# Two-block mixer: delta rule, memory attention, gated MLP, stick-breaking and band attention

A Trainium2 kernel in Tile, and a series of changes to it. Each change is traced through the code, then its result is given.

`emit` runs two blocks over 512 tokens of width 2048, with operands split into a high and a low F32R part so that `mm3` forms each product from three matmuls. `Weights` streams weight tiles through the sync queue and splits them ahead of use, while `Flow` interleaves generator tasks between the matmuls to fix the order on the tensor engine. The first block covers memory attention, a chunked delta rule and a gated MLP; the second covers stick-breaking and band attention. In `stick_breaking`, the partition is the key and the column the query: logits stay in PSUM, negated softplus sums are accumulated onto them, and `Exp` turns the result into weights. The framework orders every read and write of a tile by tracked dependencies, and slots come from pools by tag.

## The inputs

The reference program's inputs, by name, type and shape:

~~~text
x: float32 [1, 512, 2048]
mem: float32 [1, 256, 2048]
ln_g: float32 [1, 2048]
w_in: float32 [1, 2048, 6672]
gmlp_ln_g: float32 [1, 512]
gmlp_ln_b: float32 [1, 512]
gmlp_ws: float32 [1, 4, 128, 128]
gmlp_bs: float32 [1, 4, 128]
conv_w: float32 [1, 4, 3072]
dn_a_log: float32 [1, 8]
dn_dt_bias: float32 [1, 8]
dn_norm_g: float32 [1, 128]
mem_norm_g: float32 [1, 2048]
w_mem_kv: float32 [1, 2048, 1024]
w_out: float32 [1, 2048, 2048]
final_g: float32 [2048]
norm_g_2: float32 [1, 2048]
w_in_2: float32 [1, 2048, 8192]
q_norm_g_2: float32 [1, 128]
k_norm_g_2: float32 [1, 128]
rel_bias_2: float32 [1, 8, 320]
w_out_2: float32 [1, 2048, 2048]
~~~

## The kernel

This version passes the check below. Parts that the changes do not touch are left out, as marked.

~~~python
import math
import numpy as np
import concourse.bass as bass
import concourse.tile as tile
from concourse import mybir
F32 = mybir.dt.float32
F32R = mybir.dt.float32r
AF = mybir.ActivationFunctionType
ALU = mybir.AluOpType
AX = mybir.AxisListType
P = 128
S = 512
D = 2048
KT = D // P
TB = S // P
M = 256
MB = M // P
EPS = 1e-6
HD = 128
SCALE = HD ** -0.5
C_GU, C_GV, C_GZ, C_DQ, C_DK, C_DV, C_DZ = 0, 512, 1024, 1536, 2560, 3584, 4608
C_AB, C_CQ, C_CZ = 5632, 5648, 6160
NB = 2
# ... lines 24 to 31 left out
B_SQ, B_SK, B_SV, B_SG, B_CQ, B_CK, B_CV, B_CG = (1024 * _i for _i in range(8))
# ... lines 33 to 35 left out
    def __init__(self, gen, ready):
        self.gen, self.ready, self.done = gen, ready, False
class Flow:
    def __init__(self):
        self.t, self.tasks, self.at = 0.0, [], {}
    def spawn(self, gen, delay=0.0):
        t = Task(gen, self.t + delay)
        self.tasks.append(t)
        return t
    def _step(self, task):
        try:
            pe, delay = next(task.gen)
            self.t += pe
            task.ready = self.t + delay
        except StopIteration:
            task.done = True
            self.tasks.remove(task)
    def main(self, ns):
        self.t += ns
        for task in list(self.tasks):
            if task.ready <= self.t:
                self._step(task)
    def join(self, *tasks):
        while not all(t.done for t in tasks):
            ready = [t for t in self.tasks if t.ready <= self.t]
            if ready:
                for t in ready:
                    self._step(t)
            else:
                self.t = min(t.ready for t in self.tasks)
    def mark(self, key, delay):
        self.at[key] = self.t + delay
    def after(self, *keys):
        while not all(k in self.at and self.t >= self.at[k] for k in keys):
            yield 0.0, 200.0
def split(nc, hi, lo, src, scale=None, lo_engine=None):
    e = lo_engine or nc.vector
    if scale is None:
        nc.scalar.copy(hi, src)
        e.tensor_tensor(lo, src, hi.bitcast(F32), op=ALU.subtract)
    else:
        nc.scalar.activation(hi, src, AF.Copy, scale=scale)
        e.scalar_tensor_tensor(lo, src, scale, hi.bitcast(F32), op0=ALU.mult, op1=ALU.subtract)
class Weights:
    def __init__(self, nc, raw, hl, ahead):
        self.nc, self.raw, self.hl, self.ahead = nc, raw, hl, ahead
        self.src, self.done, self.made, self.count = [], {}, 0, 0
    def add(self, ap):
        self.src.append(ap)
    def prep(self, upto):
        nc = self.nc
        while self.made < min(upto, len(self.src)):
            i = self.made
            r = self.raw.tile([P, 1024], F32, name=f"wr{i}", tag="wr")
            nc.sync.dma_start(r, self.src[i])
            hi = self.hl.tile([P, 1024], F32R, name=f"wh{i}", tag="wh")
            lo = self.hl.tile([P, 1024], F32R, name=f"wl{i}", tag="wl")
            nc.scalar.copy(hi, r)
            e = nc.gpsimd if i > 16 and i % 2 else nc.vector
            e.tensor_tensor(lo, r, hi.bitcast(F32), op=ALU.subtract)
            self.done[i] = (hi, lo)
            self.made += 1
    def next(self):
        i = self.count
        self.count += 1
        self.prep(i + 1 + self.ahead)
        return self.done.pop(i)
def emit(tc, I, O, dbg=None):
    nc = tc.nc
    from contextlib import ExitStack
    with ExitStack() as st:
        c = Ctx()
        c.nc, c.tc, c.dbg, c.flow = nc, tc, dbg or {}, Flow()
        c.const = st.enter_context(tc.tile_pool(name="const", bufs=1))
        c.act = st.enter_context(tc.tile_pool(name="act", bufs=1))
        raw = st.enter_context(tc.tile_pool(name="wraw", bufs=3))
        hl = st.enter_context(tc.tile_pool(name="whl", bufs=4))
        c.ps = st.enter_context(tc.tile_pool(name="ps", bufs=2, space=bass.MemoryType.PSUM))
        c.dram = st.enter_context(tc.tile_pool(name="dram", bufs=2, space=bass.MemoryType.DRAM))
        c.w = Weights(nc, raw, hl, 2)
        for name in ("w_mem", "w_1f", "w_1v", "w_1g", "w_1o", "w_2", "w_2o"):
            for i in range(I[name].shape[0]):
                c.w.add(I[name][i])
        c.Ah = [c.act.tile([P, S], F32R, name=f"Ah{k}") for k in range(KT)]
        c.Al = [c.act.tile([P, S], F32R, name=f"Al{k}") for k in range(KT)]
        c.Mt = c.act.tile([P, KT, S], F32, name="Mt")
        c.M = [c.Mt[:, k] for k in range(KT)]
        with tc.manual_schedule(engines={mybir.EngineType.PE}):
            constants(c, I)
            first_block(c, I)
            second_block(c, I, O)
def dump(c, name, ap, idx=None):
    if name in c.dbg:
        dst = c.dbg[name] if idx is None else c.dbg[name][idx]
        c.nc.scalar.dma_start(dst, ap)
def pool(c, name, bufs):
    return c.tc.tile_pool(name=name, bufs=bufs, reuse_waits="tile")
def ptile(c, tag, name):
    return c.ps.tile([P, 512], F32, name=name, tag=tag)
def constants(c, I):
    nc, p = c.nc, c.const
    c.cols = p.tile([P, 4, KT], F32, name="cols")
    nc.scalar.dma_start(c.cols, I["gcols"])
    c.ident = p.tile([P, P], F32, name="ident")
    nc.gpsimd.dma_start(c.ident, I["consts"][:, 0])
    c.ones = p.tile([P, 1], F32, name="ones")
    nc.gpsimd.memset(c.ones, 1.0)
    c.neg_half = p.tile([P, 16], F32, name="neg_half")
    nc.gpsimd.memset(c.neg_half, -0.5)
    c.row = p.tile([P, S], F32, name="row")
    c.rx = p.tile([P, TB], F32, name="rx")
    c.rI = p.tile([P, P], F32R, name="rI")
    nc.gpsimd.tensor_copy(c.rI, c.ident)
def chunk_constants(c, I, p):
    nc = c.nc
    c.c1 = p
    c.mi = p.tile([P, 64], F32, name="mi")
    c.rM1 = p.tile([P, P], F32R, name="rM1")
    c.fold = p.tile([P, 16], F32, name="fold")
def rsqrt_small(c, out, in_, eps):
    nc = c.nc
    n = 1
    for d in in_.shape[1:]:
        n *= d
    nc.vector.tensor_scalar(out, in_, eps, None, op0=ALU.add)
    h = c.neg_half[:, :n]
    if len(out.shape) == 3:
        h = h.rearrange("p (a b) -> p a b", a=out.shape[1])
    nc.gpsimd.tensor_tensor(out, out, h, op=ALU.pow)
def split_col(c, p, name, col, n):
    nc = c.nc
    t = p.tile([P, 2, n], F32R, name=name, tag="colsplit", bufs=2)
    nc.vector.tensor_copy(t[:, 0], col)
    nc.vector.tensor_tensor(t[:, 1], col, t[:, 0].bitcast(F32), op=ALU.subtract)
    return t
def row_of(c, out, t, n):
    nc = c.nc
    for b in range(n):
        for i in range(2):
            nc.tensor.matmul(out[:, b * P:(b + 1) * P], lhsT=t[:, i, b:b + 1].to_broadcast([P, P]), rhs=c.rI,
                             start=(i == 0), stop=(i == 1))
def mm3(nc, out, lhs, rhs, start, stop, **kw):
    nc.tensor.matmul(out, lhsT=lhs[0], rhs=rhs[0], start=start, stop=False, **kw)
    nc.tensor.matmul(out, lhsT=lhs[0], rhs=rhs[1], start=False, stop=False, **kw)
    nc.tensor.matmul(out, lhsT=lhs[1], rhs=rhs[0], start=False, stop=stop, **kw)
def cut(pair, sl):
    return pair[0][:, sl], pair[1][:, sl]
def split_tiles(c, p, tag, name, src, n=S, scale=None, bufs=None):
    hi = p.tile([P, n], F32R, name=name + "h", tag=tag + "h", bufs=bufs)
    lo = p.tile([P, n], F32R, name=name + "l", tag=tag + "l", bufs=bufs)
    if len(src.shape) == 3:
        split(c.nc, *(t.rearrange("p (b t) -> p b t", b=src.shape[1]) for t in (hi, lo)), src, scale=scale)
    else:
        split(c.nc, hi, lo, src, scale=scale)
    return hi, lo
def feature(c, rhs_h=None, rhs_l=None, n=S, q=None, after=None):
    rhs_h, rhs_l = rhs_h or c.Ah, rhs_l or c.Al
    q = ptile(c, "m", f"f{c.w.count}") if q is None else q
    for half in range(2):
        wh, wl = c.w.next()
        for kk in range(8):
            k = half * 8 + kk
            mm3(c.nc, q, cut((wh, wl), slice(kk * 128, kk * 128 + 128)), (rhs_h[k], rhs_l[k]), k == 0, k == KT - 1)
            if after:
                after(k)
            c.flow.main(3 * n / 2.4 + 10)
    return q
TAGS = [["x", "x", "m", "m"], ["sc", "sc", "o", "o"]]
# ... lines 204 to 206 left out
    def run(ws, j0):
        for b in range(blocks):
            for n, w in enumerate(ws):
                for kk in range(2):
                    k = 2 * (j0 + n) + kk
                    mm3(c.nc, q[b], cut((lhs_h[k], lhs_l[k]), slice(b * P, b * P + P)),
                        cut(w, slice(kk * 512, kk * 512 + 512)), k == 0, k == KT - 1)
                    c.flow.main(650)
            if each and j0 + len(ws) == 8:
                each(b, q[b])
# ... lines 217 to 225 left out
def first_block(c, I):
    nc, tc, flow = c.nc, c.tc, c.flow
    c.kd = c.dram.tile([P, 4, M], F32, name="kmem", tag="kmem", bufs=1)
    c.vd = c.dram.tile([P, MB, 512], F32, name="vmem", tag="vmem", bufs=1)
    with pool(c, "c1", 1) as c1:
        chunk_constants(c, I, c1)
        with pool(c, "mem", 1) as p:
            memory(c, I, p)
        delta(c, I)
    c.nga = 2
    with pool(c, "gm", 2) as p:
        gates(c, I, p)
# ... lines 238 to 260 left out
def memory(c, I, p):
    nc, flow = c.nc, c.flow
    mh = [p.tile([P, M], F32R, name=f"mh{k}") for k in range(KT)]
    ml = [p.tile([P, M], F32R, name=f"ml{k}") for k in range(KT)]
    raw = lambda k: c.M[8 + k // 2][:, (k % 2) * M:(k % 2) * M + M]
    for g in range(8):
# ... lines 267 to 269 left out
        for k in (2 * g, 2 * g + 1):
            split(nc, mh[k], ml[k], raw(k), scale=c.cols[:, 0, k:k + 1])
    c.w.prep(3)
    nc.sync.dma_start(c.mi, I["consts"][:, 5, 0:64])
    nc.sync.dma_start(c.fold, I["consts"][:, 9, 0:16])
    ab = decay_weights(c, I, p)
    acc = p.tile([P, S], F32, name="macc")
    rs = p.tile([P, MB], F32, name="mrs")
    row = p.tile([P, M], F32, name="mrow_s")
    def stats():
        for g in range(8):
            t = p.tile([P, S], F32, name=f"msq{g}", tag="sq", bufs=4)
            nc.scalar.activation(t, c.M[8 + g], AF.Square, scale=D ** -0.5)
            nc.gpsimd.tensor_copy(acc, t) if g == 0 else nc.gpsimd.tensor_tensor(acc, acc, t, op=ALU.add)
            yield 0, 800
        nc.gpsimd.tensor_tensor(acc[:, 0:M], acc[:, 0:M], acc[:, M:], op=ALU.add)
        yield 0, 10000
        q = ptile(c, "x", "mss")
        for b in range(MB):
            nc.tensor.matmul(q[:, b:b + 1], lhsT=acc[:, b * P:(b + 1) * P], rhs=c.ones, start=True, stop=True)
        rsqrt_small(c, rs, q[:, 0:MB], EPS)
        t = split_col(c, p, "mcs", rs, MB)
# ... lines 292 to 306 left out
    def each(b, q):
        if b == 0:
            flow.join(st)
            for i in range(4):
                t = p.tile([P, M], F32, name=f"mk{i}", tag="mk", bufs=2)
                nc.vector.tensor_tensor(t, qs[i], row, op=ALU.mult)
                nc.sync.dma_start(c.kd[:, i], t)
                dump(c, "mk", t, i)
        t = p.tile([P, 512], F32, name=f"mv{b}", tag="mv", bufs=2)
        nc.vector.tensor_scalar(t, q, rs[:, b:b + 1], None, op0=ALU.mult)
        nc.sync.dma_start(c.vd[:, b], t)
# ... lines 318 to 320 left out
def token_norm(c, I, p):
    nc, flow = c.nc, c.flow
    acc = p.tile([P, S], F32, name="xacc")
    for k in range(KT):
        while c.w.made < (5 + k if k < 8 else 13 + (k - 8) // 2):
            yield 0, 200
        nc.sync.dma_start(c.M[k], I["xT"][:, k])
        split(nc, c.Ah[k], c.Al[k], c.M[k], scale=c.cols[:, 1, k:k + 1])
        t = p.tile([P, S], F32, name=f"xsq{k}", tag="sq", bufs=4)
        nc.scalar.activation(t, c.M[k], AF.Square, scale=D ** -0.5)
        nc.gpsimd.tensor_copy(acc, t) if k == 0 else nc.gpsimd.tensor_tensor(acc, acc, t, op=ALU.add)
    flow.mark("x", 0)
    yield 0, 5000
    q = ptile(c, "x", "xss")
    for b in range(TB):
        nc.tensor.matmul(q[:, b:b + 1], lhsT=acc[:, b * P:(b + 1) * P], rhs=c.ones, start=True, stop=True)
    rsqrt_small(c, c.rx, q[:, 0:TB], EPS)
    t = split_col(c, p, "xcs", c.rx, TB)
# ... lines 339 to 343 left out
def decay_weights(c, I, p):
    nc = c.nc
    w = p.tile([P, KT, 32], F32, name="abw")
    nc.gpsimd.memset(w, 0.0)
    nc.sync.dma_start(w[:, :, 0:16], I["w_ab"])
    nc.gpsimd.tensor_tensor(w[:, :, 0:16], w[:, :, 0:16], c.cols[:, 1].unsqueeze(2).to_broadcast([P, KT, 16]), op=ALU.mult)
    return w
def decay_projection(c, w, norm):
    nc = c.nc
    q = ptile(c, "m", "ab")
    for i in range(4):
        for g in range(4):
            k = 4 * i + g
            nc.tensor.matmul(q[g * 32:g * 32 + 32], lhsT=w[:, k], rhs=c.M[k], start=(i == 0), stop=(i == 3), tile_position=(0, g * 32))
        c.flow.main(900)
    c.flow.join(norm)
    c.ab = c.M[0]
    nc.vector.tensor_tensor(c.ab, q, c.row, op=ALU.mult)
NT = 3
def decay(c, I):
    nc = c.nc
    q = ptile(c, "x", "abT")
    for b in range(TB):
        nc.tensor.matmul(q[:, b * 16:(b + 1) * 16], lhsT=c.ab[:, b * P:(b + 1) * P], rhs=c.fold, start=True, stop=True)
    q3 = q[:, 0:TB * 16].rearrange("p (b f) -> p b f", b=TB)
    n = [P, TB, 8]
    small = c.M[1][:, 0:8 * TB * 8].rearrange("p (a b f) -> p a b f", a=8, b=TB)
    cc = c.Mt[:, 2:4].rearrange("p a (b i) -> p (a b) i", b=4)[:, 0:5]
    nc.sync.dma_start(cc[:, 0:4], I["consts"][:, 1:5])
    nc.sync.dma_start(cc[:, 4], I["consts"][:, 8])
    nc.gpsimd.tensor_copy(c.rM1, cc[:, 1])
    a, e, u, d, ru, l, g = (small[:, i] for i in range(7))
    rows = small[:, 7, 0:2]
    nc.sync.dma_start(rows, I["ab_rows"].partition_broadcast(P))
    nc.vector.tensor_tensor(a, q3[:, :, 0:8], rows[:, 0:1].to_broadcast(n), op=ALU.add)
    c.beta = c.c1.tile(n, F32, name="beta")
    nc.scalar.activation(c.beta, q3[:, :, 8:16], AF.Sigmoid)
    nc.scalar.activation(e, a, AF.Abs)
    nc.scalar.activation(e, e, AF.Exp, scale=-1.0)
    nc.vector.tensor_scalar(u, e, 1.0, None, op0=ALU.add)
    nc.vector.tensor_scalar(d, u, -1.0, None, op0=ALU.add)
    nc.vector.tensor_tensor(d, e, d, op=ALU.subtract)
# ... lines 386 to 395 left out
    c.gh = c.c1.tile(n, F32R, name="gh")
    c.gl = c.c1.tile(n, F32R, name="gl")
    nc.vector.tensor_copy(c.gh, g)
    nc.vector.tensor_tensor(c.gl, g, c.gh.bitcast(F32), op=ALU.subtract)
    c.convw = c.c1.tile([P, 24, 4], F32, name="convw")
    nc.sync.dma_start(c.convw, I["convw"])
    c.dng = c.c1.tile([P, 1], F32, name="dng")
# ... lines 403 to 406 left out
    for i in range(5):
        nc.tensor.matmul(q4[:, i], lhsT=cc[:, i], rhs=g, start=True, stop=True)
    c.eg = c.c1.tile([P, 5, TB, 8], F32, name="eg")
    nc.scalar.activation(c.eg, q4, AF.Exp)
    c.flow.mark("decay", 0)
    yield 450, 0
def delta_decays(c, s):
    nc, p = c.nc, s.p
    yield from c.flow.after("decay")
    s.E = []
    n4 = [P, TB, 64]
    mi = c.mi.unsqueeze(1).to_broadcast(n4)
    for j in range(NB):
        h = s.hb + j
        Gh = p.tile(n4, F32R, name=f"Gh{h}", tag="Gh", bufs=1)
        Gl = p.tile(n4, F32R, name=f"Gl{h}", tag="Gl", bufs=1)
        nc.gpsimd.tensor_tensor(Gh, mi, c.gh.bitcast(F32)[:, :, h:h + 1].to_broadcast(n4), op=ALU.mult)
        nc.gpsimd.tensor_tensor(Gl, mi, c.gl.bitcast(F32)[:, :, h:h + 1].to_broadcast(n4), op=ALU.mult)
        yield 0, 5000
        q = ptile(c, "x", f"df{h}")
        q4 = q[:, 0:256].rearrange("p (b i) -> p b i", b=TB)
        nc.tensor.matmul(q4, lhsT=c.rM1, rhs=Gh, start=True, stop=False)
        nc.tensor.matmul(q4, lhsT=c.rM1, rhs=Gl, start=False, stop=True)
        e = p.tile(n4, F32, name=f"E{h}", tag="E", bufs=3)
        nc.scalar.activation(e, q4, AF.Exp)
        nc.gpsimd.tensor_tensor(e, e, mi, op=ALU.mult)
        s.E.append(e)
        yield 250, 1500
    c.flow.mark(("E", s.hb), 1000)
def chunks(t):
    return t.rearrange("p (b a i) -> p b a i", b=TB, a=2)
def conv(c, p, t, y, out):
    nc = c.nc
    q = scaled_feature(c, p)
    nc.scalar.activation(y, q, AF.Copy, scale=c.convw[:, t, 3:4])
    for s in (1, 2, 3):
        nc.vector.scalar_tensor_tensor(y[:, s:], q[:, :S - s], c.convw[:, t, 3 - s:4 - s], y[:, s:],
                                       op0=ALU.mult, op1=ALU.add)
    nc.scalar.activation(out, chunks(y) if len(out.shape) == 4 else y, AF.Silu)
def delta_features(c, s, tasks):
    nc, p, flow, hb = c.nc, s.p, c.flow, s.hb
    s.KQ = []
    s.AI = p.tile([P, 2, NB, TB, 64], F32, name=f"AI{hb}", tag="AI")
    s.sc = p.tile([P, 7, NB, TB], F32, name=f"sc{hb}", tag="scal")
    for j in range(NB):
        kq = p.tile([P, TB, 4, 64], F32, name=f"kq{hb + j}", tag="kq", bufs=2 * NB)
        s.KQ.append(kq)
        k = c.M[12 + (hb + j) % 4]
        conv(c, p, 8 + hb + j, k, k)
        nc.scalar.copy(kq[:, :, ::3], chunks(k))
        flow.mark(("k", hb + j), CONV)
    tasks.append(flow.spawn(delta_keys(c, s)))
    for j in range(NB):
        h, kq = hb + j, s.KQ[j]
        conv(c, p, h, c.M[4 + h], kq[:, :, 1:3])
        nc.scalar.activation(chunks(c.M[4 + h]), kq[:, :, 2:0:-1], AF.Square, scale=math.sqrt(EPS * HD))
        flow.mark(("q", h), CONVQ)
    s.V = []
    for j in range(NB):
        h = hb + j
        v = p.tile([P, S], F32, name=f"v{h}", tag="t", bufs=NT)
        conv(c, p, 16 + h, v, v)
        dump(c, "vc", v, h)
        s.V.append(v)
        flow.mark(("v", h), CONV)
        if j == 0:
            tasks.append(flow.spawn(delta_queries(c, s)))
def delta_keys(c, s):
    nc, p, flow, hb = c.nc, s.p, c.flow, s.hb
    AI, sc = s.AI, s.sc
    s.KD = []
    yield from flow.after(("E", hb))
    for j in range(NB):
        h, kq = hb + j, s.KQ[j]
        yield from flow.after(("k", h))
        q = ptile(c, "x", f"kT{h}")
        for b in range(TB):
            nc.tensor.transpose(q[:, b * P:(b + 1) * P], c.M[12 + h % 4][:, b * P:(b + 1) * P], c.ident)
        ss, rk, nk, sA, Qn, kds = (sc[:, i, j] for i in range(6))
        junk = p.tile([P, P], F32, name=f"jk{h}", tag="r")
        for b in range(TB):
            nc.scalar.activation(junk, q[:, b * P:(b + 1) * P], AF.Square, accum_out=ss[:, b:b + 1])
        nc.vector.tensor_scalar(ss, ss, EPS, None, op0=ALU.add)
        nc.gpsimd.tensor_tensor(rk, ss, c.neg_half[:, 0:TB], op=ALU.pow)
        bt = c.beta[:, :, h]
        nc.vector.tensor_tensor(kds, rk, c.eg[:, 1, :, h], op=ALU.mult)
# ... lines 493 to 495 left out
        kd = p.tile([P, TB, P], F32, name=f"kd{h}", tag="kd", bufs=2 * NB)
        nn = [P, TB, P]
        nc.vector.tensor_tensor(kd, q.rearrange("p (b d) -> p b d", b=TB), kds.unsqueeze(2).to_broadcast(nn), op=ALU.mult)
        s.KD.append(kd)
        n4 = [P, TB, 64]
        for m, f in enumerate((sA, rk)):
            nc.gpsimd.tensor_tensor(AI[:, m, j], s.E[j], f.unsqueeze(2).to_broadcast(n4), op=ALU.mult)
        yield 900, 0
        pair_products(c, s, j, 0, "kk")
        yield 500, 0
    NU = NB * TB
    AI3 = AI[:, 0].rearrange("p h t i -> p (h t) i")
    d1 = c.dram.tile([4, NU, 32, 32], F32, name=f"d1_{hb}", tag="d1")
    d2 = c.dram.tile([4, NU, 32, 32], F32, name=f"d2_{hb}", tag="d2")
    quarters = [(u, slice(u * 32, u * 32 + 32), slice(u % 2 * 32, u % 2 * 32 + 32)) for u in range(4)]
    for u, pr, co in quarters:
        nc.sync.dma_start(d1[u].rearrange("u j i -> j u i"), AI3[pr, :, co])
    A = c.Mt[0:4 * NU, 0:2].rearrange("p a (j i) -> p (a j) i", i=32)
    X = c.Mt[0:4 * NU, 2:4].rearrange("p a (j i) -> p (a j) i", i=32)
    tmp = p.tile([4 * NU, 512], F32, name=f"it{hb}", tag="it", bufs=1)
    nc.sync.dma_start(A, d1.rearrange("a u j i -> (a u) j i"))
    nc.gpsimd.memset(X, 0.0)
    nc.gpsimd.memset(X.rearrange("p a b -> p (a b)")[:, ::33], 1.0)
    DA, DX = (bass.AP(t.tensor, t.offset, [t.ap[0], [16 * 33, 2], [32, 16], [1, 16]]) for t in (A, X))
    for j in range(15):
        n = [4 * NU, 2, j + 1, 15 - j]
        t = tmp[:, 0:2 * (j + 1) * (15 - j)].rearrange("p (a m i) -> p a m i", a=2, m=j + 1)
        nc.vector.tensor_tensor(t, DA[:, :, j:j + 1, j + 1:].to_broadcast(n), DX[:, :, 0:j + 1, j:j + 1].to_broadcast(n), op=ALU.mult)
        nc.vector.tensor_tensor(DX[:, :, 0:j + 1, j + 1:], DX[:, :, 0:j + 1, j + 1:], t, op=ALU.subtract)
    U, V = X[:, 0:16, 16:], A[:, 16:, 0:16]
    for m in range(0, 16, 2):
        n = [4 * NU, 2, 16, 16 - m]
        t = tmp[:, 0:32 * (16 - m)].rearrange("p (m i j) -> p m i j", m=2, i=16)
        nc.vector.tensor_tensor(t, X[:, m:m + 2, m:16].unsqueeze(2).to_broadcast(n),
                                A[:, m:16, 16:].rearrange("p j i -> p i j").unsqueeze(1).to_broadcast(n), op=ALU.mult)
        nc.vector.tensor_reduce(V[:, m:m + 2], t, axis=AX.X, op=ALU.add, negate=True)
    for i in range(0, 16, 2):
        n = [4 * NU, 16, 2, i + 2]
        t = tmp[:, 0:32 * (i + 2)].rearrange("p (m i j) -> p m i j", m=16, i=2)
        nc.vector.tensor_tensor(t, V[:, :, 0:i + 2].unsqueeze(2).to_broadcast(n),
                                X[:, 16:18 + i, 16 + i:18 + i].rearrange("p j i -> p i j").unsqueeze(1).to_broadcast(n), op=ALU.mult)
        nc.vector.tensor_reduce(U[:, :, i:i + 2], t, axis=AX.X, op=ALU.add)
    nc.sync.dma_start(d2.rearrange("a u j i -> (a u) j i"), X)
    s.TT = p.tile([P, NB, TB, 64], F32, name=f"TT{hb}", tag="TT")
    T3 = s.TT.rearrange("p h t i -> p (h t) i")
    nc.gpsimd.memset(s.TT, 0.0)
    for u, pr, co in quarters:
        nc.sync.dma_start(T3[pr, :, co], d2[u].rearrange("u j i -> j u i"))
    TU = p.tile([P, NU, 32], F32, name=f"TU{hb}", tag="TU", bufs=1)
    nc.vector.transpose(TU, T3[:, :, 0:32])
    yield 0, INV
    W = p.tile([P, NU, 32], F32, name=f"iw{hb}", tag="iw", bufs=1)
    q = ptile(c, "x", f"i1_{hb}")[:, 0:NU * 32].rearrange("p (u i) -> p u i", u=NU)
    halves = [(slice(a * 64, a * 64 + 32), slice(a * 64 + 32, a * 64 + 64)) for a in range(2)]
    for a, (lo, hi) in enumerate(halves):
        for u in range(NU):
            nc.tensor.matmul(q[hi, u], lhsT=AI3[lo, u, 32:64], rhs=TU[lo, u], start=True, stop=True,
                             tile_position=(a * 64, a * 64 + 32))
    for lo, hi in halves:
        nc.vector.tensor_copy(W[hi], q[hi])
    yield 600, 2000
    q = ptile(c, "x", f"i2_{hb}")[:, 0:NU * 32].rearrange("p (u i) -> p u i", u=NU)
    for a, (lo, hi) in enumerate(halves):
        for u in range(NU):
            nc.tensor.matmul(q[lo, u], lhsT=W[hi, u], rhs=T3[hi, u, 32:64], start=True, stop=True,
                             tile_position=(a * 64 + 32, a * 64))
    for lo, hi in halves:
        nc.vector.tensor_scalar(T3[lo, :, 32:64], q[lo], -1.0, None, op0=ALU.mult)
    dump(c, "TT", s.TT, hb // NB)
    flow.mark(("T", hb), 1500)
    yield 600, 0
def pair_products(c, s, j, m, name):
    nc, kq = c.nc, s.KQ[j]
    q = ptile(c, "x", f"{name}{s.hb + j}")[:, 0:256].rearrange("p (b i) -> p b i", b=TB)
    for b in range(TB):
        for a in range(2):
            nc.tensor.matmul(q[a * 64:a * 64 + 64, b], lhsT=kq[:, b, 3 * a], rhs=kq[:, b, (3 * a, 1 + a)[m]], start=True, stop=True)
    nc.vector.tensor_tensor(s.AI[:, m, j], s.AI[:, m, j], q, op=ALU.mult)
def delta_queries(c, s):
    nc, p, flow, hb = c.nc, s.p, c.flow, s.hb
    s.NV = []
    for j in range(NB):
        h, kq = hb + j, s.KQ[j]
        yield from flow.after(("q", h), ("E", hb))
        pair_products(c, s, j, 1, "kq")
        yield 500, 0
# ... lines 582 to 597 left out
def delta_scan(c, s, before):
# ... lines 599 to 602 left out
    KQ, NV, TT, AI, KD = s.KQ, s.NV, s.TT, s.AI, s.KD
    PO = [ptile(c, "o", f"po{hb + j}") for j in range(NB)]
    ot = [p.tile([P, TB, P], F32, name=f"ot{hb + j}", tag="ot", bufs=NB) for j in range(NB)]
    state = [None] * NB
    for n in range(8):
        b, a = divmod(n, 2)
        pa, po = slice(a * 64, a * 64 + 64), slice(64 - a * 64, 128 - a * 64)
        q, r, vn = [], [], []
        for j in range(NB):
# ... lines 612 to 614 left out
            if n:
                nc.tensor.matmul(q[j][:, 0:128], lhsT=KQ[j][:, b, 2 * a:2 * a + 2], rhs=state[j], start=True, stop=True)
                rt = p.tile([P, P], F32, name=f"r{h}_{n}", tag="r")
                nc.vector.scalar_tensor_tensor(rt[pa], q[j][pa, 0:128], c.eg[pa, 0, b, h:h + 1], r[j], op0=ALU.mult, op1=ALU.add)
                r[j] = rt[pa]
        if n:
            yield 220 * NB, LAT
        for j in range(NB):
            h = hb + j
            nc.tensor.matmul(q[j][pa, 128:256], lhsT=TT[pa, j, b], rhs=r[j], start=True, stop=True)
            t = p.tile([P, P], F32, name=f"vn{h}_{n}", tag="vn")
            nc.vector.tensor_scalar(t[pa], q[j][pa, 128:256], s.sc[pa, 4, j, b:b + 1], None, op0=ALU.mult)
            vn.append(t[pa])
        yield 110 * NB, LAT
        for j in range(NB):
            h = hb + j
            if n < 7:
                nc.tensor.matmul(q[j][:, 256:384], lhsT=KD[j][pa, b], rhs=vn[j], start=True, stop=True)
                t = p.tile([P, P], F32, name=f"s{h}_{n}", tag="s", bufs=2 * NB)
                if n:
                    nc.vector.scalar_tensor_tensor(t, state[j], c.eg[:, 2 + a, b, h:h + 1], q[j][:, 256:384], op0=ALU.mult, op1=ALU.add)
                else:
                    nc.vector.tensor_copy(t, q[j][:, 256:384])
                state[j] = t
        for j in range(NB):
            h = hb + j
            w = PO[j][po, b * P:(b + 1) * P]
            nc.tensor.matmul(w, lhsT=AI[pa, 1, j, b], rhs=vn[j], start=True, stop=True)
            if n:
                nc.scalar.copy(ot[j][po, b], q[j][po, 0:128])
                nc.vector.scalar_tensor_tensor(ot[j][po, b], ot[j][po, b], c.eg[po, 4, b, h:h + 1], w, op0=ALU.mult, op1=ALU.add)
            else:
                nc.vector.tensor_copy(ot[j][po, b], w)
        yield 320 * NB, LAT
    f = p.tile([P, 2, NB, TB], F32, name=f"of{hb}", tag="of")
    for j in range(NB):
        junk = p.tile([P, P], F32, name=f"oj{hb + j}", tag="r")
        for b in range(TB):
            nc.scalar.activation(junk, ot[j][:, b], AF.Square, scale=HD ** -0.5, accum_out=f[:, 0, j, b:b + 1])
    nc.vector.tensor_tensor(f[:, 0], f[:, 0], s.sc[:, 6], op=ALU.add)
    rsqrt_small(c, f[:, 1], f[:, 0], EPS * EPS * HD)
    for j in range(NB):
        nc.vector.tensor_tensor(ot[j], ot[j], f[:, 1, j].unsqueeze(2).to_broadcast([P, TB, P]), op=ALU.mult)
    yield 0, OT
    for j in range(NB):
        h = hb + j
        q = ptile(c, "x", f"oT{h}")
        for b in range(TB):
            nc.tensor.transpose(q[:, b * P:(b + 1) * P], ot[j][:, b], c.ident)
        nc.scalar.activation(chunks(c.M[4 + h]), chunks(q)[:, :, ::-1], AF.Copy, scale=c.dng)
        dump(c, "ob", c.M[4 + h], h)
        yield 430, 0
LAT = 2200
INV = 52000
CONV = 11000
CONVQ = 11000
OT = 7000
def gates(c, I, p):
# ... lines 673 to 677 left out
    c.km = [p.tile([P, 4, M], F32R, name=f"km{i}", bufs=1) for i in "hl"]
    c.vm = [p.tile([P, MB, 512], F32R, name=f"vm{i}", bufs=1) for i in "hl"]
# ... lines 680 to 695 left out
def gate(c, p, k):
    nc = c.nc
    t = scaled_feature(c, p)
    nc.scalar.activation(t, t, AF.Silu)
    nc.vector.tensor_tensor(c.M[k], c.M[k], t, op=ALU.mult)
def cross_attention(c, h, p, qhl, before):
# ... lines 702 to 704 left out
    pr = p.tile([P, TB, M], F32, name=f"xp{h}", tag="xp", bufs=1)
    st = p.tile([P, 3, TB], F32, name=f"xs{h}", tag="xs")
# ... lines 707 to 734 left out
def gmlp(c, I, p):
    nc, flow = c.nc, c.flow
    ws = p.tile([P, 4, P], F32, name="gws", bufs=1)
# ... lines 738 to 740 left out
    bs = p.tile([P, 4, P], F32, name="gbs", bufs=1)
    nc.sync.dma_start(bs, I["gbs"].partition_broadcast(P))
    ln = p.tile([P, 2, 512], F32, name="gln", bufs=1)
# ... lines 744 to 746 left out
    v = p.tile([P, TB, 512], F32, name="gv", bufs=1)
    st = p.tile([P, TB, 6], F32, name="gst", bufs=1)
    mv = p.tile([P, TB, 2], F32, name="gmv", bufs=1)
    rs = p.tile([P, TB], F32, name="grs", bufs=1)
    def each(b, q):
        nc.scalar.activation(v[:, b], q, AF.Gelu_apprx_tanh, scale=c.rx[:, b:b + 1])
        nc.vector.bn_stats(st[:, b], v[:, b])
        nc.vector.bn_aggr(mv[:, b], st[:, b])
        rsqrt_small(c, rs[:, b:b + 1], mv[:, b, 1:2], EPS)
        nc.vector.tensor_scalar(v[:, b], v[:, b], mv[:, b, 0:1], rs[:, b:b + 1], op0=ALU.subtract, op1=ALU.mult)
        nc.gpsimd.tensor_tensor(v[:, b], v[:, b], ln[:, 0], op=ALU.mult)
        nc.gpsimd.tensor_tensor(v[:, b], v[:, b], ln[:, 1], op=ALU.add)
    def mix():
        for g in range(4):
            q = ptile(c, "x", f"gs{g}")
            for b in range(TB):
                nc.tensor.matmul(q[:, b * P:(b + 1) * P], lhsT=v[:, b, g * P:(g + 1) * P], rhs=ws[:, g], start=True, stop=True)
            n = [P, TB, P]
            t = p.tile(n, F32, name=f"gs{g}", tag="gt")
            nc.vector.tensor_tensor(t, q.rearrange("p (b t) -> p b t", b=TB), bs[:, g:g + 1].to_broadcast(n), op=ALU.add)
            nc.gpsimd.tensor_tensor(c.M[g], c.M[g], t.rearrange("p b t -> p (b t)"), op=ALU.mult)
            yield 950, 500
    token_group(c, c.Ah, c.Al, TB, 1, each=each)
    return flow.spawn(mix(), 11000)
def boundary(c, I, p):
    nc, flow = c.nc, c.flow
    g1, g1sq = c.cols[:, 3], p.tile([P, KT], F32, name="g1sq", bufs=1)
# ... lines 774 to 776 left out
    def load():
        if len(xs) < KT:
            xs.append(p.tile([P, S], F32, name=f"bx{len(xs)}", tag="bx"))
            nc.sync.dma_start(xs[-1], I["xT"][:, len(xs) - 1])
    def operand(k):
        if k < KT - 1:
            split(nc, c.Ah[k], c.Al[k], c.M[k], scale=c.cols[:, 2, k:k + 1])
# ... lines 784 to 802 left out
    def rest():
        q = ptile(c, "o", "bss")
        for i in range(2):
            for b in range(TB):
                nc.tensor.matmul(q[:, i * TB + b:i * TB + b + 1], lhsT=acc[:, i, b * P:(b + 1) * P], rhs=c.ones, start=True, stop=True)
        rsqrt_small(c, r1, q[:, 0:TB], EPS)
        nc.vector.tensor_tensor(m2, q[:, TB:2 * TB], r1, op=ALU.mult)
# ... lines 810 to 820 left out
def second_block(c, I, O):
    nc, tc, flow = c.nc, c.tc, c.flow
    c.y = c.dram.tile([KT, P, S], F32, name="y", tag="y", bufs=1)
    with pool(c, "c2", 1) as c2:
        c.c2 = c2
        c.r = c2.tile([P, 4, TB], F32, name="br")
        c.acc = c2.tile([P, 2, S], F32, name="bacc")
# ... lines 828 to 833 left out
def attention(c, I, rest):
    nc, tc, flow = c.nc, c.tc, c.flow
    with pool(c, "b2", 2) as p:
        cc = p.tile([P, 4, P], F32, name="cc2", tag="gt")[:, 0:2]
        nc.sync.dma_start(cc, I["consts"][:, 6:8])
        c.rneg = p.tile([P, 3, P], F32R, name="rneg", bufs=1)
        nc.vector.tensor_copy(c.rneg[:, 0:2], cc[:, 0:2])
        nc.vector.tensor_scalar(c.rneg[:, 2], cc[:, 0], 1e30, None, op0=ALU.mult)
        gqk = p.tile([P, 3], F32, name="gqk", bufs=1)
        nc.sync.dma_start(gqk[:, 0:2], I["gqk"])
        nc.vector.scalar_tensor_tensor(gqk[:, 2:3], gqk[:, 0:1], SCALE, gqk[:, 1:2], op0=ALU.mult, op1=ALU.mult)
        c.gqk = gqk[:, 2:3]
        c.qkv = [c.dram.tile([4, P, TB, 512], F32, name=f"qkv{i}", tag=f"qkv{i}", bufs=1) for i in range(3)]
# ... lines 847 to 866 left out
def output(c, O):
    nc = c.nc
    with pool(c, "fin", 4) as p:
        ys = []
        def load():
            k = len(ys)
            if k < KT:
                ys.append(p.tile([P, S], F32, name=f"fy{k}", tag="fy"))
                nc.sync.dma_start(ys[k], c.y[k])
                nc.gpsimd.tensor_tensor(ys[k], ys[k], c.row1, op=ALU.mult)
        for k in range(3):
            load()
# ... lines 879 to 883 left out
def scaled_feature(c, p, scale=None):
    nc = c.nc
    q = feature(c)
    t = p.tile([P, S], F32, name=f"sf{c.w.count}", tag="ga", bufs=c.nga)
    if scale is None:
        nc.vector.tensor_tensor(t, q, c.row, op=ALU.mult)
    else:
        nc.vector.scalar_tensor_tensor(t, q, scale, c.row, op0=ALU.mult, op1=ALU.mult)
    return t
def token_columns(c, p, i, g, norm=False):
    nc = c.nc
    def each(b, q):
        c.flow.join(*c.rest)
        t = p.tile([P, 512], F32, name=f"tc{i}{g}_{b}", tag="ga", bufs=c.nga)
        nc.vector.tensor_scalar(t, q, c.r[:, 3, b:b + 1], None, op0=ALU.mult)
        if norm:
            t3 = t.rearrange("p (h d) -> p h d", h=4)
            sq = p.tile([P, 512], F32, name=f"tq{i}{g}_{b}", tag="gt")
            m = p.tile([P, 2, 4], F32, name=f"tm{i}{g}_{b}", tag="tm")
# ... lines 903 to 908 left out
def load_columns(c, p, i, h):
    r = p.tile([P, TB, P], F32, name=f"lc{i}_{h}", tag=f"lc{i}", bufs=1)
    c.nc.sync.dma_start(r, c.qkv[i][h // 4, :, :, h % 4 * P:(h % 4 + 1) * P])
    return r
def split_values(c, p, h, r):
    vh = p.tile([P, TB, P], F32R, name=f"vh{h}", tag="vh")
    vl = p.tile([P, TB, P], F32R, name=f"vl{h}", tag="vl")
    split(c.nc, vh, vl, r)
    return vh, vl
def stick_breaking(c, p, h, q, k, v, before):
# ... lines 919 to 921 left out
    groups = ((2, 3), (1,), (0,))
    Z, ZG, T, sps, W = {}, {}, {}, {}, {}
    for g, tag, spare in zip(groups, ("sc", "sc", "o"), ("gt", "gt", "wl")):
        n = sum(S - b * P for b in g)
        zg = ZG[g[0]] = ptile(c, tag, f"sz{h}_{g[0]}")[:, :n]
        t = T[g[0]] = p.tile([P, S], F32, name=f"st{h}_{g[0]}", tag=spare)[:, :n]
        o = 0
        for b in g:
            Z[b] = zg[:, o:o + S - b * P]
            mm3(nc, Z[b], cut(k, slice(b * P, b * P + P)), cut(q, slice(b * P, S)), o == 0, False, skip_group_check=True)
            o += S - b * P
        nc.scalar.activation(t, zg, AF.Abs)
        nc.scalar.activation(t, t, AF.Exp, scale=-1.0)
    for g in groups:
        n = sum(S - b * P for b in g)
        t, zg = T[g[0]], ZG[g[0]]
        nc.scalar.activation(t, t, AF.Ln, bias=1.0)
        nc.vector.scalar_tensor_tensor(t, zg, 0.0, t, op0=ALU.max, op1=ALU.add)
        o = 0
        for b in g:
            nc.gpsimd.affine_select(t[:, o:o + P], t[:, o:o + P], pattern=[[1, P]], compare_op=ALU.is_gt, fill=0.0, base=0, channel_multiplier=-1)
            o += S - b * P
        sp = split_tiles(c, p, f"sp{g[0]}", f"sp{h}_{g[0]}", t, n, bufs=1)
# ... lines 945 to 948 left out
    def weights(g):
        n = sum(S - b * P for b in g)
        for b in g:
            z = Z[b]
            nc.tensor.matmul(z[:, 0:P], lhsT=c.rI, rhs=c.rneg[:, 2], start=False, stop=False, skip_group_check=True)
            for i in range(2):
                nc.tensor.matmul(z, lhsT=c.rneg[:, 0], rhs=sps[b][i], start=False, stop=(b == TB - 1 and i == 1), skip_group_check=True)
            for b2 in range(b + 1, TB):
                o = (b2 - b) * P
                for i in range(2):
                    nc.tensor.matmul(z[:, o:], lhsT=c.rneg[:, 1], rhs=sps[b2][i], start=False, stop=(b2 == TB - 1 and i == 1),
                                     skip_group_check=True)
        w = p.tile([P, S], F32, name=f"sw{h}_{g[0]}", tag="gt")[:, :n]
        nc.scalar.activation(w, ZG[g[0]], AF.Exp)
        w = split_tiles(c, p, "w", f"sw{h}_{g[0]}", w, n)
        o = 0
        for b in g:
            W[b] = cut(w, slice(o, o + S - b * P))
            o += S - b * P
    def product(b):
        mm3(nc, y[:, b * P:], (v[0][:, b], v[1][:, b]), W[b], b == TB - 1, b == 0, skip_group_check=True)
    y = ptile(c, "o", f"sy{h}")
    yield 4900, SB[0]
# ... lines 972 to 984 left out
BD = (1500, 4000, 2500, 4500)
SB = (8500, 2000, 2000, 4000)
def blocks(t):
    return t.rearrange("p (b t) -> p b t", b=TB)
def band_attention(c, I, p, h, before):
# ... lines 990 to 996 left out
    bias = p.tile([P, 512], F32, name=f"cb{h}", tag="cb", bufs=1)
# ... lines 998 to 1011 left out
    st = p.tile([P, 3, TB], F32, name=f"cs{h}", tag="cs")
    pr = []
    for b in range(TB):
# ... lines 1015 to 1018 left out
        t = p.tile([P, m], F32, name=f"cp{h}_{b}", tag=tag, bufs=1)[:, :n]
# ... lines 1020 to 1030 left out
    def transposed(b):
        n = S - b * P
        t = ptile(c, "sc", f"ct{h}_{b}")[:, :n]
        for u in range(b, TB):
            nc.tensor.transpose(t[:, (u - b) * P:(u - b + 1) * P], pr[u][:, b * P:(b + 1) * P], c.ident)
        w[b] = split_tiles(c, p, "w", f"cw{h}_{b}", t, n)
    def product(b):
        mm3(nc, y[:, b * P:], (v[0][:, b], v[1][:, b]), w[b], b == 0, b == TB - 1, skip_group_check=True)
# ... lines 1039 to 1048 left out
def feature_tiles(w, starts):
    t = np.stack([w[:, s:s + 128] for s in starts])
    t = t.reshape(len(starts), 2, 8, P, 128).transpose(0, 1, 3, 2, 4)
    return np.ascontiguousarray(t).reshape(len(starts) * 2, P, 1024)
def token_tiles(w, starts):
    t = np.stack([w[:, s:s + 512] for s in starts])
    t = t.reshape(len(starts), 8, 2, P, 512).transpose(0, 1, 3, 2, 4)
    return np.ascontiguousarray(t).reshape(len(starts) * 8, P, 1024)
def by_partition(v):
    return np.ascontiguousarray(v.reshape(KT, P).T)
# ... lines 1059 to 1106 left out
def kernel(**inputs):
    import concourse.bacc as bacc
    from concourse.bass_utils import run_bass_kernel_spmd
    nc = bacc.Bacc("TRN2", target_bir_lowering=False, num_devices=1)
    arrays = layout(**{k: np.asarray(v) for k, v in inputs.items()})
    ins = {k: nc.dram_tensor("in_" + k, v.shape, mybir.dt.from_np(v.dtype), kind="ExternalInput").ap() for k, v in arrays.items()}
    out = nc.dram_tensor("out_0_dram", (D, S), F32, kind="ExternalOutput").ap()
    with tile.TileContext(nc) as tc:
        emit(tc, ins, {"out": out})
    r = run_bass_kernel_spmd(nc, [{"in_" + k: v for k, v in arrays.items()}], core_ids=[0])
    return np.ascontiguousarray(r.results[0]["out_0_dram"].T).reshape(1, S, D)
~~~

## The check

Each version is built for the chip and then run in the instruction-level simulator with its race detector on. The run must end, and the outputs must be finite and agree with the reference within bounds. A version can fail by a data race (a PSUM bank conflict among them), a semaphore race, a deadlock, NaN or inf, wrong values, a read of memory that it has not written, or a refusal by the build. The simulator fills memory that was never written with NaN and refuses most reads of bytes that still belong to an earlier tile. Tile gives a tile its slot at its first write; tiles of one tag take their slots in the order in which the code first writes them, while other ready work may be reordered; a deadlock over slots is found when the kernel is built.

## Change 1, to the kernel above

~~~diff
--- before.py
+++ after.py
@@ -150,8 +150,10 @@
     nc = c.nc
     c.c1 = p
     c.mi = p.tile([P, 64], F32, name="mi")
+    nc.scalar.dma_start(c.mi, I["consts"][:, 5, 0:64])
     c.rM1 = p.tile([P, P], F32R, name="rM1")
     c.fold = p.tile([P, 16], F32, name="fold")
+    nc.scalar.dma_start(c.fold, I["consts"][:, 9, 0:16])
 def rsqrt_small(c, out, in_, eps):
     nc = c.nc
     n = 1
@@ -270,8 +272,6 @@
         for k in (2 * g, 2 * g + 1):
             split(nc, mh[k], ml[k], raw(k), scale=c.cols[:, 0, k:k + 1])
     c.w.prep(3)
-    nc.sync.dma_start(c.mi, I["consts"][:, 5, 0:64])
-    nc.sync.dma_start(c.fold, I["consts"][:, 9, 0:16])
     ab = decay_weights(c, I, p)
     acc = p.tile([P, S], F32, name="macc")
     rs = p.tile([P, MB], F32, name="mrs")
@@ -345,7 +345,7 @@
     nc = c.nc
     w = p.tile([P, KT, 32], F32, name="abw")
     nc.gpsimd.memset(w, 0.0)
-    nc.sync.dma_start(w[:, :, 0:16], I["w_ab"])
+    nc.scalar.dma_start(w[:, :, 0:16], I["w_ab"])
     nc.gpsimd.tensor_tensor(w[:, :, 0:16], w[:, :, 0:16], c.cols[:, 1].unsqueeze(2).to_broadcast([P, KT, 16]), op=ALU.mult)
     return w
 def decay_projection(c, w, norm):
@@ -836,9 +836,8 @@
     with pool(c, "b2", 2) as p:
         cc = p.tile([P, 4, P], F32, name="cc2", tag="gt")[:, 0:2]
         nc.sync.dma_start(cc, I["consts"][:, 6:8])
-        c.rneg = p.tile([P, 3, P], F32R, name="rneg", bufs=1)
-        nc.vector.tensor_copy(c.rneg[:, 0:2], cc[:, 0:2])
-        nc.vector.tensor_scalar(c.rneg[:, 2], cc[:, 0], 1e30, None, op0=ALU.mult)
+        c.rneg = p.tile([P, 2, P], F32R, name="rneg", bufs=1)
+        nc.vector.tensor_copy(c.rneg, cc)
         gqk = p.tile([P, 3], F32, name="gqk", bufs=1)
         nc.sync.dma_start(gqk[:, 0:2], I["gqk"])
         nc.vector.scalar_tensor_tensor(gqk[:, 2:3], gqk[:, 0:1], SCALE, gqk[:, 1:2], op0=ALU.mult, op1=ALU.mult)
@@ -950,7 +949,6 @@
         n = sum(S - b * P for b in g)
         for b in g:
             z = Z[b]
-            nc.tensor.matmul(z[:, 0:P], lhsT=c.rI, rhs=c.rneg[:, 2], start=False, stop=False, skip_group_check=True)
             for i in range(2):
                 nc.tensor.matmul(z, lhsT=c.rneg[:, 0], rhs=sps[b][i], start=False, stop=(b == TB - 1 and i == 1), skip_group_check=True)
             for b2 in range(b + 1, TB):
@@ -960,6 +958,10 @@
                                      skip_group_check=True)
         w = p.tile([P, S], F32, name=f"sw{h}_{g[0]}", tag="gt")[:, :n]
         nc.scalar.activation(w, ZG[g[0]], AF.Exp)
+        o = 0
+        for b in g:
+            nc.gpsimd.affine_select(w[:, o:o + P], w[:, o:o + P], pattern=[[1, P]], compare_op=ALU.is_gt, fill=0.0, base=0, channel_multiplier=-1)
+            o += S - b * P
         w = split_tiles(c, p, "w", f"sw{h}_{g[0]}", w, n)
         o = 0
         for b in g:
~~~

The change loads `c.mi` and `c.fold` in `chunk_constants` and `w_ab` through the scalar queue, and replaces the `c.rneg[:, 2]` mask matmul in `weights` with an `affine_select` on `w` after the `Exp`. Two things are to be checked: whether `c.mi` and `c.fold` are loaded before every read, and whether each `Exp` result that reaches `split_tiles` is finite and zero where masked.

`chunk_constants` runs before `memory` and `delta` under `with pool(c, "c1", 1) as c1:`, so both `nc.scalar.dma_start` calls stand in the code ahead of every reader. `decay` reads `c.fold` as `rhs`, and `delta_decays` multiplies by `mi`. Each read depends on the write of the same tile, so both loads precede their reads.

In `weights`, a kept entry (query above key) has its own softplus subtracted through `c.rneg[:, 0]`, which sums rows from the key onward. It ends at or below zero, up to rounding.

An entry with key at or above query gets nothing subtracted. The earlier `affine_select` set all the softplus rows it sums to 0.0, and the `c.rneg[:, 1]` matmuls start at column `P` or later. Group `(2, 3)` therefore hands `Exp` 2 × 8256 raw logits, each a sum of 128 products that no printed line bounds. Above 88.7 the result passes 3.4e38, and `Exp` writes inf into `w`. The new `affine_select` fills 0.0 by index, so the inf would not reach `split_tiles`, but it runs after the inf exists, and the check counts inf.

Verdict: it produces NaN or inf.

Result: the version produced NaN or inf.

~~~text
NonfiniteError: dt.float32@sz0_2_8159_set:[[512, 128], [1, 384]]_acted has 323 nonfinite elements, 0.6571451822916667%
~~~

## Change 2, to the kernel above

~~~diff
--- before.py
+++ after.py
@@ -150,8 +150,10 @@
     nc = c.nc
     c.c1 = p
     c.mi = p.tile([P, 64], F32, name="mi")
+    nc.scalar.dma_start(c.mi, I["consts"][:, 5, 0:64])
     c.rM1 = p.tile([P, P], F32R, name="rM1")
     c.fold = p.tile([P, 16], F32, name="fold")
+    nc.scalar.dma_start(c.fold, I["consts"][:, 9, 0:16])
 def rsqrt_small(c, out, in_, eps):
     nc = c.nc
     n = 1
@@ -270,8 +272,6 @@
         for k in (2 * g, 2 * g + 1):
             split(nc, mh[k], ml[k], raw(k), scale=c.cols[:, 0, k:k + 1])
     c.w.prep(3)
-    nc.sync.dma_start(c.mi, I["consts"][:, 5, 0:64])
-    nc.sync.dma_start(c.fold, I["consts"][:, 9, 0:16])
     ab = decay_weights(c, I, p)
     acc = p.tile([P, S], F32, name="macc")
     rs = p.tile([P, MB], F32, name="mrs")
@@ -345,7 +345,7 @@
     nc = c.nc
     w = p.tile([P, KT, 32], F32, name="abw")
     nc.gpsimd.memset(w, 0.0)
-    nc.sync.dma_start(w[:, :, 0:16], I["w_ab"])
+    nc.scalar.dma_start(w[:, :, 0:16], I["w_ab"])
     nc.gpsimd.tensor_tensor(w[:, :, 0:16], w[:, :, 0:16], c.cols[:, 1].unsqueeze(2).to_broadcast([P, KT, 16]), op=ALU.mult)
     return w
 def decay_projection(c, w, norm):
@@ -836,9 +836,8 @@
     with pool(c, "b2", 2) as p:
         cc = p.tile([P, 4, P], F32, name="cc2", tag="gt")[:, 0:2]
         nc.sync.dma_start(cc, I["consts"][:, 6:8])
-        c.rneg = p.tile([P, 3, P], F32R, name="rneg", bufs=1)
-        nc.vector.tensor_copy(c.rneg[:, 0:2], cc[:, 0:2])
-        nc.vector.tensor_scalar(c.rneg[:, 2], cc[:, 0], 1e30, None, op0=ALU.mult)
+        c.rneg = p.tile([P, 2, P], F32R, name="rneg", bufs=1)
+        nc.vector.tensor_copy(c.rneg, cc)
         gqk = p.tile([P, 3], F32, name="gqk", bufs=1)
         nc.sync.dma_start(gqk[:, 0:2], I["gqk"])
         nc.vector.scalar_tensor_tensor(gqk[:, 2:3], gqk[:, 0:1], SCALE, gqk[:, 1:2], op0=ALU.mult, op1=ALU.mult)
@@ -950,7 +949,6 @@
         n = sum(S - b * P for b in g)
         for b in g:
             z = Z[b]
-            nc.tensor.matmul(z[:, 0:P], lhsT=c.rI, rhs=c.rneg[:, 2], start=False, stop=False, skip_group_check=True)
             for i in range(2):
                 nc.tensor.matmul(z, lhsT=c.rneg[:, 0], rhs=sps[b][i], start=False, stop=(b == TB - 1 and i == 1), skip_group_check=True)
             for b2 in range(b + 1, TB):
@@ -959,7 +957,12 @@
                     nc.tensor.matmul(z[:, o:], lhsT=c.rneg[:, 1], rhs=sps[b2][i], start=False, stop=(b2 == TB - 1 and i == 1),
                                      skip_group_check=True)
         w = p.tile([P, S], F32, name=f"sw{h}_{g[0]}", tag="gt")[:, :n]
-        nc.scalar.activation(w, ZG[g[0]], AF.Exp)
+        nc.vector.tensor_scalar(w, ZG[g[0]], 0.0, None, op0=ALU.min)
+        nc.scalar.activation(w, w, AF.Exp)
+        o = 0
+        for b in g:
+            nc.gpsimd.affine_select(w[:, o:o + P], w[:, o:o + P], pattern=[[1, P]], compare_op=ALU.is_gt, fill=0.0, base=0, channel_multiplier=-1)
+            o += S - b * P
         w = split_tiles(c, p, "w", f"sw{h}_{g[0]}", w, n)
         o = 0
         for b in g:
~~~

The change moves three constant loads to the scalar queue and replaces the `c.rneg[:, 2]` mask matmul with a clamp at zero before `Exp` and an `affine_select` after it. Two things are to be checked: whether the clamp leaves every unmasked value of `ZG[g[0]]` as it was, and whether the `affine_select` zeroes exactly the entries of `w` that the removed matmul masked.

`weights` adds to each logit z the product of `c.rneg[:, 0]` with `sps[b]`, the negated softplus sum over rows from the key onward, and then `c.rneg[:, 1]` with later blocks. A kept entry thus holds z − softplus(z) minus sums of softplus values, none of them negative. Since softplus(z) is at least z, the total is at most zero up to rounding, and `op0=ALU.min` with 0.0 changes nothing beyond that rounding. A masked entry, still its raw logit, is brought to at most 0, so `Exp` gives at most 1.

The `affine_select` keeps column i of partition p where i − p > 0, which is query above key. Offsets are 0 and 256 in group `(2, 3)` and 0 in the other two, the starts of `Z[b][:, 0:P]` where the removed matmul wrote. It is also the predicate already applied to the softplus tile, so the filled entries are those with key at or above query.

`w` passes from vector to scalar to gpsimd and then to `split_tiles`, each step dependent on the one before.

Verdict: it passes the check.

Result: the version passed the check.

## Change 3, to the kernel above

~~~diff
--- before.py
+++ after.py
@@ -150,8 +150,10 @@
     nc = c.nc
     c.c1 = p
     c.mi = p.tile([P, 64], F32, name="mi")
+    nc.scalar.dma_start(c.mi, I["consts"][:, 5, 0:64])
     c.rM1 = p.tile([P, P], F32R, name="rM1")
     c.fold = p.tile([P, 16], F32, name="fold")
+    nc.scalar.dma_start(c.fold, I["consts"][:, 9, 0:16])
 def rsqrt_small(c, out, in_, eps):
     nc = c.nc
     n = 1
@@ -270,8 +272,6 @@
         for k in (2 * g, 2 * g + 1):
             split(nc, mh[k], ml[k], raw(k), scale=c.cols[:, 0, k:k + 1])
     c.w.prep(3)
-    nc.sync.dma_start(c.mi, I["consts"][:, 5, 0:64])
-    nc.sync.dma_start(c.fold, I["consts"][:, 9, 0:16])
     ab = decay_weights(c, I, p)
     acc = p.tile([P, S], F32, name="macc")
     rs = p.tile([P, MB], F32, name="mrs")
@@ -345,7 +345,7 @@
     nc = c.nc
     w = p.tile([P, KT, 32], F32, name="abw")
     nc.gpsimd.memset(w, 0.0)
-    nc.sync.dma_start(w[:, :, 0:16], I["w_ab"])
+    nc.scalar.dma_start(w[:, :, 0:16], I["w_ab"])
     nc.gpsimd.tensor_tensor(w[:, :, 0:16], w[:, :, 0:16], c.cols[:, 1].unsqueeze(2).to_broadcast([P, KT, 16]), op=ALU.mult)
     return w
 def decay_projection(c, w, norm):
~~~

The change issues the loads of `c.mi` and `c.fold` from `chunk_constants` and the load of `w_ab` in `decay_weights` on the scalar queue instead of the sync queue. Two things are to be checked: whether the `w_ab` load stays ordered between the memset and the multiply on `w`, and whether `c.mi` and `c.fold` hold their slots from the earlier first write to their last read.

In `decay_weights`, `nc.gpsimd.memset(w, 0.0)` writes all 16 × 32 columns, the load writes `w[:, :, 0:16]`, and the gpsimd multiply reads and rewrites that slice. Overlapping writes give the load a dependency on the memset, and the multiply one on the load, whichever queue issues it. The Trainium skill, on the page "DMA: Bandwidth & Descriptors", says that the data has landed once the full increment of 16 has arrived, for a transfer issued from either SP or ACT. The memset needs only its fresh slot, so the scalar queue's wait for it ends.

`c.mi` takes 64 × 4 = 256 bytes per partition and `c.fold` 64 bytes. Each is the sole tile of its tag in `c1`, a pool with one buffer per tag, so no later tile asks for either slot.

The pool stays open through `memory` and `delta`. The readers are `decay`, which itself still allocates `c.beta` from `c.c1`, and `delta_decays`, which waits for the `"decay"` mark. Writing earlier lengthens the hold without displacing anything, and every read follows its load.

Verdict: it passes the check.

Result: the version passed the check.

## Change 4, to the kernel above

~~~diff
--- before.py
+++ after.py
@@ -959,7 +959,12 @@
                     nc.tensor.matmul(z[:, o:], lhsT=c.rneg[:, 1], rhs=sps[b2][i], start=False, stop=(b2 == TB - 1 and i == 1),
                                      skip_group_check=True)
         w = p.tile([P, S], F32, name=f"sw{h}_{g[0]}", tag="gt")[:, :n]
-        nc.scalar.activation(w, ZG[g[0]], AF.Exp)
+        nc.vector.tensor_scalar(w, ZG[g[0]], 0.0, None, op0=ALU.min)
+        nc.scalar.activation(w, w, AF.Exp)
+        o = 0
+        for b in g:
+            nc.gpsimd.affine_select(w[:, o:o + P], w[:, o:o + P], pattern=[[1, P]], compare_op=ALU.is_gt, fill=0.0, base=0, channel_multiplier=-1)
+            o += S - b * P
         w = split_tiles(c, p, "w", f"sw{h}_{g[0]}", w, n)
         o = 0
         for b in g:
~~~

The change keeps the `c.rneg[:, 2]` mask matmul and adds, in `weights`, a clamp of `ZG[g[0]]` at zero before `Exp` and an `affine_select` on `w` after it. Two things are to be checked: whether every unmasked value is at most zero up to rounding before the clamp, and whether the `affine_select` at each offset `o` keeps exactly the entries that the mask matmul keeps.

For a kept entry, `c.rneg[:, 0]` subtracts the softplus of every kept row from its own key onward, and `c.rneg[:, 1]` subtracts those of later blocks. The first term alone gives z − softplus(z), which is never above zero, and the remaining terms only lower it. Only rounding can lie above 0.0, so `op0=ALU.min` leaves the weights as they were up to that rounding. Masked entries carry the `c.rneg[:, 2]` term of magnitude 1e30, stay far below zero under the clamp, and leave `Exp` as 0.

The `affine_select` keeps column i of partition p where i − p > 0. The mask matmul writes `z[:, 0:P]`, and `z` starts at 0 and 256 in group `(2, 3)` and at 0 in `(1,)` and `(0,)`. `o += S - b * P` walks the same starts. Entries it fills are therefore already 0.

The clamp reads PSUM on the vector engine after the group's matmuls; `Exp`, the gpsimd select and `split_tiles` then follow on the SBUF tile `w` in dependency order. No tile is added.

Verdict: it passes the check.

Result: the version passed the check.

## Change 5, on top of change 4

~~~diff
--- before.py
+++ after.py
@@ -959,8 +959,7 @@
                     nc.tensor.matmul(z[:, o:], lhsT=c.rneg[:, 1], rhs=sps[b2][i], start=False, stop=(b2 == TB - 1 and i == 1),
                                      skip_group_check=True)
         w = p.tile([P, S], F32, name=f"sw{h}_{g[0]}", tag="gt")[:, :n]
-        nc.vector.tensor_scalar(w, ZG[g[0]], 0.0, None, op0=ALU.min)
-        nc.scalar.activation(w, w, AF.Exp)
+        nc.scalar.activation(w, ZG[g[0]], AF.Exp)
         o = 0
         for b in g:
             nc.gpsimd.affine_select(w[:, o:o + P], w[:, o:o + P], pattern=[[1, P]], compare_op=ALU.is_gt, fill=0.0, base=0, channel_multiplier=-1)
~~~

The change removes the clamp at zero in `weights`, so that `Exp` reads `ZG[g[0]]` in PSUM directly and writes `w`, with the `affine_select` after it unchanged. Two things are to be checked: whether every value of `ZG[g[0]]` is low enough for `Exp` to stay finite, and whether `Exp` reads `ZG[g[0]]` only after the last accumulating matmul of its group.

Each diagonal block still receives `lhsT=c.rI, rhs=c.rneg[:, 2]`, so an entry with key at or above query holds its logit minus 1e30, and `Exp` returns 0. A kept entry holds z − softplus(z) minus further softplus sums, at most zero up to rounding, so `Exp` returns about 1 or less. Columns beyond `P` have queries above every key of the block and are all kept. No argument comes near the 88.7 where fp32 overflows.

Group `(2, 3)` issues five matmuls for block 2 (one mask, two `c.rneg[:, 0]`, two `c.rneg[:, 1]`) and three for block 3; `(1,)` issues seven and `(0,)` nine. All stand before `nc.scalar.activation(w, ZG[g[0]], AF.Exp)`, which reads the columns they write and so depends on them. The Trainium skill's page "PSUM — Partial Sum Buffer" says that matmuls start and complete in program order, so the last one closes the sum.

ScalarE may read PSUM, and the gpsimd `affine_select` touches only the SBUF tile `w`, filling entries that are already 0.

Verdict: it passes the check.

Result: the version passed the check.

## Change 6, on top of change 2

~~~diff
--- before.py
+++ after.py
@@ -272,6 +272,8 @@
         for k in (2 * g, 2 * g + 1):
             split(nc, mh[k], ml[k], raw(k), scale=c.cols[:, 0, k:k + 1])
     c.w.prep(3)
+    nc.sync.dma_start(c.mi, I["consts"][:, 5, 0:64])
+    nc.sync.dma_start(c.fold, I["consts"][:, 9, 0:16])
     ab = decay_weights(c, I, p)
     acc = p.tile([P, S], F32, name="macc")
     rs = p.tile([P, MB], F32, name="mrs")
@@ -957,8 +959,7 @@
                     nc.tensor.matmul(z[:, o:], lhsT=c.rneg[:, 1], rhs=sps[b2][i], start=False, stop=(b2 == TB - 1 and i == 1),
                                      skip_group_check=True)
         w = p.tile([P, S], F32, name=f"sw{h}_{g[0]}", tag="gt")[:, :n]
-        nc.vector.tensor_scalar(w, ZG[g[0]], 0.0, None, op0=ALU.min)
-        nc.scalar.activation(w, w, AF.Exp)
+        nc.scalar.activation(w, ZG[g[0]], AF.Exp)
         o = 0
         for b in g:
             nc.gpsimd.affine_select(w[:, o:o + P], w[:, o:o + P], pattern=[[1, P]], compare_op=ALU.is_gt, fill=0.0, base=0, channel_multiplier=-1)
~~~

The change loads `c.mi` and `c.fold` a second time from the sync queue in `memory`, and removes the clamp before `Exp` in `weights`. Two things are to be checked: whether the second loads of `c.mi` and `c.fold` are ordered against the first loads and all readers, and whether `w` is finite and correctly masked after `Exp` and `affine_select` without the clamp.

`c.mi` and `c.fold` are written first from the scalar queue in `chunk_constants`, then from the sync queue in `memory`, from the same slices of `I["consts"]`. The second write overlaps the first, so it depends on its completion. The readers, `decay` and `delta_decays`, depend in turn on the second load. The values are the same and the order is fixed, so this place holds.

In `weights`, the version it starts from has no mask matmul. A kept entry ends at z − softplus(z) or lower, at most zero. An entry with key at or above query loses nothing: `c.rneg[:, 0]` sums softplus rows from the key onward, all set to 0.0 by the earlier `affine_select`, and `c.rneg[:, 1]` reaches only columns from `P` on.

With the clamp gone, `Exp` reads those raw logits from PSUM, 2 × 8256 of them in group `(2, 3)`. No printed line bounds these sums of 128 products, and above 88.7 the result is inf in `w`. The `affine_select` would then put 0.0 there, but the check counts the inf already written.

Verdict: it produces NaN or inf.

Result: the version produced NaN or inf.

~~~text
NonfiniteError: dt.float32@sz0_2_8161_set:[[512, 128], [1, 384]]_acted has 323 nonfinite elements, 0.6571451822916667%
~~~

## Change 7, to the kernel above

~~~diff
--- before.py
+++ after.py
@@ -950,7 +950,6 @@
         n = sum(S - b * P for b in g)
         for b in g:
             z = Z[b]
-            nc.tensor.matmul(z[:, 0:P], lhsT=c.rI, rhs=c.rneg[:, 2], start=False, stop=False, skip_group_check=True)
             for i in range(2):
                 nc.tensor.matmul(z, lhsT=c.rneg[:, 0], rhs=sps[b][i], start=False, stop=(b == TB - 1 and i == 1), skip_group_check=True)
             for b2 in range(b + 1, TB):
~~~

The change removes from `weights` the matmul of `c.rI` with `c.rneg[:, 2]` that accumulates into the first `P` columns of each `Z[b]`. Two things are to be checked: whether the entries of `w` that this matmul masked are still zero when `product` reads them, and whether `Exp` of every value left in `ZG[g[0]]` stays finite.

After the diff, `Z[b]` receives only the softplus sums in `weights`. For an entry with key at or above query, `c.rneg[:, 0]` sums softplus rows from the key onward, and the `affine_select` on `t` has set every such row to 0.0 for that query. `c.rneg[:, 1]` starts at column `(b2 - b) * P`, outside the diagonal block. The entry remains the raw logit, `Exp` makes it a positive weight, and `product` would read it through `W[b]`. Future keys would enter the sum: wrong values.

`Exp` comes before `product` in every group, so it meets its own fault first. A kept entry holds at most z − softplus(z), never above zero. Group `(2, 3)`, with `n` = 384, also holds two diagonal blocks of 8256 formerly masked entries each. These are raw sums of 128 products that no printed line bounds, while fp32 `Exp` overflows above 88.7. The softplus avoids this through `AF.Abs` and `scale=-1.0`; this `Exp` reads `ZG[g[0]]` directly and writes inf into `w`, which then goes on to `split_tiles`.

Verdict: it produces NaN or inf.

Result: the version produced NaN or inf.

~~~text
NonfiniteError: dt.float32@sz0_2_8160_set:[[512, 128], [1, 384]]_acted has 323 nonfinite elements, 0.6571451822916667%
~~~
